# A change to a kernel

A Trainium2 kernel in raw Bass. Each change is traced through the code before it is run; then its result is given, and at the end why.

## The inputs

From the reference program:

~~~python
D_MODEL = 1024
BATCH = 1
SEQ = 1024
DEPTH = 1
DEC_BATCH = 8
DEC_SEQ = 4
PAST_LEN = 4096
PAGE_SIZE = 128
HEAD_DIM = 64
ATT_WIDTH = D_MODEL // 2
ATT_HEADS = ATT_WIDTH // HEAD_DIM
ATT_BRANCHES = ((128, 1), (512, 4), (2048, 16))
ATT_WINDOW = max(w for w, _ in ATT_BRANCHES)
ATT_SCALE = HEAD_DIM ** -0.5
HGRN_WIDTH = D_MODEL // 2
HGRN_DK = 128
HGRN_DV = 128
HGRN_HEADS = HGRN_WIDTH // HGRN_DK
HGRN_CHUNK = 64
MIX_WIDTH = ATT_WIDTH + HGRN_WIDTH
IN_SPLITS = (ATT_WIDTH, ATT_WIDTH, ATT_WIDTH, HGRN_WIDTH, HGRN_WIDTH, HGRN_WIDTH, HGRN_WIDTH)
IN_COLS = sum(IN_SPLITS)
N_KEYS = 128
N_EXPERTS = N_KEYS * N_KEYS
PEER_HEADS = 8
PEER_DKEY = 256
PEER_TOPK = 16
PEER_BLOCK = 128
EPS = 1e-6
kernel_name = "hybrid_dilated_attn_hgrn2_peer_step"
_drawn_inputs = setup_inputs
def setup_inputs(seed: int = 0) -> dict:
    key = jax.random.key(seed)
    ks = jax.random.split(key, 20)
    f32 = jnp.float32
    win_buf = min(ATT_WINDOW, PAST_LEN)
    nrm = lambda k, shape, s: jax.random.normal(k, shape, f32) * s
    return {
        "x_prompt": nrm(ks[0], (BATCH, SEQ, D_MODEL), 1.0),
        "x_sample": nrm(ks[1], (DEC_BATCH, DEC_SEQ, D_MODEL), 1.0),
        "cache_k_win": nrm(ks[2], (DEPTH, DEC_BATCH, win_buf, ATT_HEADS, HEAD_DIM), 1.0),
        "cache_v_win": nrm(ks[3], (DEPTH, DEC_BATCH, win_buf, ATT_HEADS, HEAD_DIM), 1.0),
        "state_hgrn": nrm(ks[4], (DEPTH, DEC_BATCH, HGRN_HEADS, HGRN_DK, HGRN_DV), 0.5),
        "norm1_w": 1.0 + nrm(ks[5], (DEPTH, D_MODEL), 0.02),
        "w_in": nrm(ks[6], (DEPTH, D_MODEL, IN_COLS), D_MODEL ** -0.5),
        "hgrn_norm_w": 1.0 + nrm(ks[7], (DEPTH, HGRN_DV), 0.02),
        "hgrn_lb_logits": nrm(ks[8], (DEPTH + 1, HGRN_WIDTH), 0.1),
        "w_out": nrm(ks[9], (DEPTH, MIX_WIDTH, D_MODEL), MIX_WIDTH ** -0.5),
        "norm2_w": 1.0 + nrm(ks[10], (DEPTH, D_MODEL), 0.02),
        "peer_wq": nrm(ks[11], (DEPTH, D_MODEL, PEER_HEADS * PEER_DKEY), D_MODEL ** -0.5),
        "peer_sub_keys": nrm(ks[12], (DEPTH, PEER_HEADS, 2, N_KEYS, PEER_DKEY // 2), (PEER_DKEY // 2) ** -0.5),
        "peer_u": nrm(ks[13], (DEPTH, N_EXPERTS, D_MODEL), D_MODEL ** -0.5),
        "peer_v": nrm(ks[14], (DEPTH, N_EXPERTS, D_MODEL), 0.5),
        "norm_f_w": 1.0 + nrm(ks[15], (D_MODEL,), 0.02),
    }
def setup_inputs(seed=0):
    import zlib
    import numpy as np
    out = dict(_drawn_inputs(seed))
    spreads = {}
    factors = {}
    for name, (base, spread) in spreads.items():
        noise = np.random.default_rng([zlib.crc32(name.encode()), seed]).standard_normal(out[name].shape)
        drawn = base * np.exp(spread * noise) if base else spread * noise
        out[name] = __import__('jax').numpy.asarray(drawn.astype(out[name].dtype))
    for name, factor in factors.items():
        out[name] = (out[name] * factor).astype(out[name].dtype)
    return out
~~~

## The kernel

This version passes the check below. Parts that the changes do not touch are left out, as marked.

~~~python
from contextlib import ExitStack
import concourse.bass as bass
from concourse import mybir
F32 = mybir.dt.float32
F16 = mybir.dt.float16
I32 = mybir.dt.int32
U32 = mybir.dt.uint32
ALU = mybir.AluOpType
ACT = mybir.ActivationFunctionType
AX = mybir.AxisListType
P = 128
D = 1024
# ... lines 13 to 15 left out
NS = SB * ST
T = SEQ + NS
TT = SEQ // P
# ... lines 19 to 25 left out
PH, PK, TOPK = 8, 128, 16
LOWEST = -3.0e38
# ... lines 28 to 40 left out
ROWS = 2 * P
TD = T - ROWS
# ... lines 43 to 55 left out
SHIFT = (NB - ST) // 4
# ... lines 57 to 60 left out
def load_expert(sp, x, slots, e, k, loaded):
    v, acts, gates = slots
    sp.dma_start(v[:, k, :], x["experts"][e * PK:(e + 1) * PK, D:2 * D]).then_inc(loaded[k], 16)
    sp.dma_start(acts[:, k, :], x["acts"][e]).then_inc(loaded[k], 16)
    sp.dma_start(gates[:, k, :], x["gates"][e]).then_inc(loaded[k], 16)
def shift_window(sp, x, n, windows_shifted):
    name, b, quarter = ("k", "v")[n % 2], n // 8, n // 2 % 4
    at0, at1 = quarter * SHIFT, (quarter + 1) * SHIFT
    sp.dma_start(x[f"{name}_win_sample"][b, at0:at1, :],
                 x[f"cache_{name}"][b, at0 + ST:at1 + ST, :]).then_inc(windows_shifted, 16)
SHIFTS_IN, SHIFTS_ATTEND = 12, 36
class Rows:
    def __init__(self, nc, c, m, x, half, name):
        sem = lambda n: c.enter_context(nc.semaphore(f"{name}_{n}"))
        self.half, self.table = half, x["experts"]
        self.slots, self.sums, self.row = m["row_slots"], m["row_sums"], m["x_row"]
        self.index, self.weight = m["row_index"], m["row_weight"]
# ... lines 78 to 87 left out
    def dot(self, dve, k):
# ... lines 89 to 94 left out
        dve.tensor_tensor_reduce(self.slots[:, s, 0:D], self.slots[:, s, 0:D], self.row, 1.0, 0.0,
                                 ALU.mult, ALU.add, self.dots[:, s:s + 1]).then_inc(self.dot_ready, 1)
    def scale(self, act, k):
# ... lines 98 to 103 left out
        act.activation(self.scaled[:, s:s + 1], self.acts[:, s:s + 1], ACT.Copy,
                       scale=self.weight[:, self.half, k:k + 1]).then_inc(self.scale_ready, 1)
    def add(self, dve, k):
# ... lines 107 to 111 left out
        dve.scalar_tensor_tensor(out=total, in0=self.slots[:, s, D:2 * D], scalar=self.scaled[:, s:s + 1], in1=total,
                                 op0=ALU.mult, op1=ALU.add).then_inc(self.row_added, 1)
# ... lines 114 to 155 left out
def project_in(nc, x, m, kv_out, windows_shifted):
    psum, xn, feat, at = m["psum"], m["xn"], m["feat"], m["at"]
    parts = xn.bitcast(F16).rearrange("p c (k t) -> p c k t", k=2)
    with ExitStack() as c:
# ... lines 160 to 190 left out
        def _(sp):
# ... lines 192 to 207 left out
        def _(pool):
# ... lines 209 to 213 left out
            pool.iota(m["io16"].bitcast(I32), pattern=[[1, 16]], base=0, channel_multiplier=0).then_inc(consts_ready, 1)
            pool.memset(m["eps"], EPS).then_inc(consts_ready, 1)
            pool.wait_ge(consts_ready, 5)
            pool.tensor_copy(m["io16"], m["io16"].bitcast(I32)).then_inc(consts_ready, 1)
            pool.wait_ge(consts_ready, 6)
        @block.scalar
        def _(act):
# ... lines 221 to 234 left out
            for q in range(DC):
                act.wait_ge(x_scaled, q + 1)
                act.copy(parts[:, q, 0, :], sq[:, q % 2, :]).then_inc(x_hi_ready, 1)
# ... lines 238 to 245 left out
        def _(pe):
# ... lines 247 to 271 left out
            for i in range(2):
                for p in range(2):
                    pe.wait_ge(w_lo_ready, (5 + i) * 2 + p + 1)
                    n0 = (2 * i + p) * 9
                    for t in range(9):
                        rows = P if t < TT else NS
                        pe.wait_ge(tile_free, n0 + t + 1)
                        for q in range(DC):
                            for w_part, x_part in PRODUCTS:
                                last = pe.matmul(psum[0:rows, 6 + (n0 + t) % 2, 0:256],
                                                 parts[:, q, x_part, t * P:t * P + rows], w_parts[:, p, w_part, q, :],
# ... lines 283 to 288 left out
        def _(dve):
# ... lines 290 to 299 left out
            def x_low_part(q):
                dve.wait_ge(x_hi_ready, q + 1)
                dve.tensor_tensor(parts[:, q, 1, :], sq[:, q % 2, :], parts[:, q, 0, :],
# ... lines 303 to 340 left out
def attend_prompt(nc, x, m, kv_out, windows_shifted):
    psum, at, arena = m["psum"], m["at"], m["arena"]
    with ExitStack() as c:
# ... lines 344 to 355 left out
        assert word <= WORDS
# ... lines 357 to 370 left out
        PAIRS = 2
        BLOCKS = PAIRS * 2 * TT
        TILES = PAIRS * TT
        tile = [n // 2 % TT for n in range(BLOCKS)]
        pieces = [1 if i < 4 else 2 for i in tile]
        before = [sum(pieces[:n]) for n in range(BLOCKS + 1)]
        PIECES = before[-1]
        SPARE = 4
        @block.sync
        def _(sp):
# ... lines 381 to 386 left out
        def _(pool):
# ... lines 388 to 393 left out
        def _(pe):
            with pe.Fori(0, H // 2 // PAIRS) as turns:
                def scores(n):
                    pair, half, i = n // (2 * TT), n % 2, tile[n]
                    r = slice(64 * half, 64 * half + 64)
# ... lines 399 to 410 left out
                def turn(n):
                    i = tile[n]
                    pe.wait_ge(exp_ready, turns * BLOCKS + n + 1)
                    for b in range(pieces[n]):
                        pe.wait_ge(piece_copied, turns * PIECES + before[n] + b + SPARE - 1)
                        for k in range(4 * b, min(i + 1, 4 * b + 4)):
                            last = pe.transpose(psum[:, 4 + (before[n] + b) % 2, (k % 4) * P:(k % 4 + 1) * P],
                                                probs[:, n % 2, k * P:(k + 1) * P], m["ident"])
                        last.then_inc(piece_ready, 1)
                def values(n):
                    pair, half, i = n // (2 * TT), n % 2, tile[n]
                    pe.wait_ge(piece_copied, turns * PIECES + before[n + 1] + SPARE)
                    pe.sem_inc(settled["pe"], 1)
                    pe.wait_ge(out_copied, turns * TILES + n // 2 + 1)
                    pe.sem_inc(settled["pe"], 1)
                    for k in range(i + 1):
                        last = pe.matmul(psum[:, 6 + n // 2 % 2, 64 * half:64 * half + 64],
                                         turned[:, n % 2, k * P:(k + 1) * P],
                                         arena[:, bass.ds(V0 + k * 512 + turns * (PAIRS * P) + pair * P + 64 * half, 64)],
                                         start=k == 0, stop=k == i)
                    last.then_inc(values_ready, 1)
                def turn_out(t):
                    pe.wait_ge(out_scaled, turns * TILES + t + 1)
# ... lines 434 to 444 left out
                turn_out(TILES - 1)
        @block.vector
        def _(dve):
            dve.sem_inc(scores_read, 2)
            dve.wait_ge(bias_loaded, 16)
            with dve.Fori(0, H // 2 // PAIRS) as turns:
                def add_bias(n):
# ... lines 452 to 454 left out
                    dve.wait_ge(piece_copied, turns * PIECES + SPARE + (before[n - 1] if n else -pieces[-1]))
                    dve.sem_inc(settled["dve"], 1)
                    scores = psum[:, 2 * (n % 2):2 * (n % 2) + 2, :].rearrange("p a b -> p (a b)")
                    dve.tensor_tensor_reduce(probs[:, n % 2, 0:width], scores[:, 0:width],
                                             bias[:, SEQ - width:SEQ], 1.0, LOWEST, ALU.add, ALU.max,
# ... lines 460 to 463 left out
                def scale_out(t):
# ... lines 465 to 468 left out
                    dve.tensor_tensor(out_tok[:, t % 2, :].rearrange("p (h d) -> p h d", h=2),
                                      psum[:, 6 + t % 2, 0:P].rearrange("p (h d) -> p h d", h=2),
                                      inv[:, t % 2, :].unsqueeze(2).broadcast_to([P, 2, 64]),
# ... lines 472 to 476 left out
                scale_out(TILES - 1)
        @block.scalar
        def _(act):
# ... lines 480 to 482 left out
            with act.Fori(0, H // 2 // PAIRS) as turns:
# ... lines 484 to 489 left out
                def copy_pieces(n):
# ... lines 491 to 493 left out
                    for b in range(pieces[n]):
                        s, e = 512 * b, min(width, 512 * b + 512)
                        act.wait_ge(piece_ready, turns * PIECES + before[n] + b + 1)
                        act.copy(turned[:, n % 2, s:e],
                                 psum[:, 4 + (before[n] + b) % 2, 0:e - s]).then_inc(piece_copied, 1)
                def copy_out(t):
                    pair, i = divmod(t, TT)
                    act.wait_ge(out_turned, turns * TILES + t + 1)
# ... lines 502 to 511 left out
                copy_out(TILES - 2)
                copy_out(TILES - 1)
def hgrn(nc, x, m, windows_shifted):
    psum, at, feat, mix, hi = m["psum"], m["at"], m["feat"], m["mix"], m["hi"]
    GT = 4 * T
    with ExitStack() as c:
# ... lines 518 to 531 left out
        assert word <= WORDS, word
# ... lines 533 to 556 left out
        def _(sp):
# ... lines 558 to 568 left out
        def _(act):
# ... lines 570 to 591 left out
        def _(pe):
# ... lines 593 to 603 left out
            def pairs_and_updates(t):
                tok = slice(t * P, (t + 1) * P)
# ... lines 606 to 611 left out
                for j in range(4):
                    if t >= 1:
                        pe.wait_ge(update_read, G * (4 * t + j - 3))
                    rows = slice(CH * j, CH * j + CH)
# ... lines 616 to 638 left out
            tok = slice(SEQ, T)
# ... lines 640 to 656 left out
            for n in range(2 * G):
                g, half = divmod(n, 2)
# ... lines 659 to 662 left out
                last = pe.matmul(psum[:, 4 + n % 4, :].rearrange("p (b v) -> p b v", b=4),
                                 k_tok[0:NS, TT, g * P:(g + 1) * P],
                                 hi_only[:, 4 * half:4 * half + 4, g * P:(g + 1) * P], start=True, stop=True)
# ... lines 666 to 682 left out
        def _(dve):
# ... lines 684 to 687 left out
            for g in range(G):
                dve.tensor_tensor(eq[:, g, 0:SEQ].rearrange("p (n c) -> p n c", c=CH), chunks[:, g],
                                  chunks[:, g, :, mid:mid + 1].broadcast_to([P, NCH, CH]), ALU.subtract)
                dve.tensor_tensor(eq[:, g, SEQ:T].rearrange("p (n c) -> p n c", c=ST), chunks_s[:, g],
                                  chunks_s[:, g, :, mid_s:mid_s + 1].broadcast_to([P, SB, ST]), ALU.subtract)
# ... lines 693 to 697 left out
            dve.tensor_tensor(carry[:, :, 1:NCH], ends[:, :, 0:NCH - 1], chunks[:, :, 1:NCH, mid], ALU.add)
# ... lines 699 to 714 left out
            for t in range(TT):
# ... lines 716 to 718 left out
                dve.tensor_tensor(masked, psum[:, 2, :].rearrange("p (g t) -> p g t", g=G),
                                  causal.unsqueeze(1).broadcast_to([P, G, P]), ALU.mult).then_inc(masked_ready, 1)
                for j in range(4):
# ... lines 722 to 726 left out
                    for g in range(G):
                        dve.scalar_tensor_tensor(out=sum_state[:, (n + 1) % 2, g, :], in0=sum_state[:, n % 2, g, :],
                                                 scalar=carry[:, g, n:n + 1], in1=psum[:, 4 + j, g * P:(g + 1) * P],
                                                 op0=ALU.mult, op1=ALU.add).then_inc(update_read, 1)
# ... lines 731 to 739 left out
            dve.tensor_tensor(masked[0:NS, :, 0:NS], psum[0:NS, 2, 0:P].rearrange("p (g t) -> p g t", g=G),
                              causal_s[0:NS].unsqueeze(1).broadcast_to([NS, G, NS]), ALU.mult).then_inc(masked_ready, 1)
            dve.tensor_tensor(state_s, state_s, carry_s[:, 0].unsqueeze(3).broadcast_to([P, G, SB, P]), ALU.mult)
# ... lines 743 to 748 left out
            for n in range(2 * G):
                g, half = divmod(n, 2)
                dve.wait_ge(update_ready, NCH + n + 1)
                dve.tensor_tensor(state_s[:, g, 4 * half:4 * half + 4, :], state_s[:, g, 4 * half:4 * half + 4, :],
                                  psum[:, 4 + n % 4, :].rearrange("p (b v) -> p b v", b=4),
                                  ALU.add).then_inc(update_read, 1)
            dve.drain()
            dve.tensor_tensor(state_s, state_s, carry_s[:, 1].unsqueeze(3).broadcast_to([P, G, SB, P]), ALU.mult)
            dve.drain().then_inc(step_dve, 1)
            dve.tensor_tensor(eq, mix[:, 4:8, :], mix[:, 4:8, :], ALU.mult)
            for g in range(G):
                dve.tensor_copy(masked[:, g, :], m["ident"][:, 32 * g:32 * g + 1].broadcast_to([P, P]))
# ... lines 761 to 764 left out
            dve.tensor_scalar(mean.rearrange("p (k n) -> p k n", k=NSL), psum[:, 4:4 + NSL, 0:SL], 1.0 / DK, EPS,
                              ALU.mult, ALU.add)
# ... lines 767 to 775 left out
def attend_sample(nc, x, m):
# ... lines 777 to 779 left out
    with ExitStack() as c:
# ... lines 781 to 792 left out
        assert word + 4 * NKEY + KT * 512 <= WORDS
# ... lines 794 to 798 left out
        assert word <= F0 + 8 * T
# ... lines 800 to 818 left out
        def _(sp):
# ... lines 820 to 842 left out
        def _(pool):
# ... lines 844 to 846 left out
        def _(pe):
            def scores(b):
                rows = slice(32 * (b % ROUND), 32 * (b % ROUND) + 32)
# ... lines 850 to 891 left out
        def _(dve):
            dve.wait_ge(zeroed, 1)
            for h in range(H):
                r = slice(64 * (h % 2), 64 * (h % 2) + 64)
# ... lines 896 to 904 left out
            dve.tensor_tensor(lbt[:, 3, :], lbt[:, 1, :], lbt[:, 2, :], ALU.add)
# ... lines 906 to 910 left out
            dve.tensor_scalar(lbt[:, 6, :], lbt[:, 5, :], -1.0, 1.0, ALU.mult, ALU.add)
            dve.drain()
            dve.wait_ge(decay_act, 2)
            for g in range(G):
                dve.tensor_scalar(f[:, g, :], f[:, g, :], lbt[:, 6, g:g + 1], lbt[:, 5, g:g + 1], ALU.mult, ALU.add)
            dve.drain()
            dve.tensor_scalar(k, f, -1.0, 1.0, ALU.mult, ALU.add)
            dve.drain().then_inc(decay_dve, 1)
            def sum_decays():
                dve.wait_ge(decay_act, 3)
                for g in range(G):
                    dve.tensor_tensor_scan(f[:, g, :], resets, f[:, g, :], 0.0, ALU.mult, ALU.add)
                dve.drain()
            def add_bias(r):
                dve.wait_ge(keys_used, ROUND * r + ROUND)
                scores = psum[:, 2 * r:2 * r + 2, :].rearrange("p a b -> p (a b)")
                dve.tensor_tensor_reduce(probs[:, r, :], scores[:, 0:NCOL], bias[:, r, :], 1.0, LOWEST,
                                         ALU.add, ALU.max, top[:, r, :])
# ... lines 929 to 936 left out
            def write_out(r):
# ... lines 938 to 942 left out
                new = slice(SEQ + ROUND * ST * r, SEQ + ROUND * ST * (r + 1))
                for h in range(H):
                    rows, q = slice(64 * (h % 2), 64 * (h % 2) + 64), h // 2
# ... lines 946 to 957 left out
        def _(act):
# ... lines 959 to 982 left out
def project_out(nc, x, m):
# ... lines 984 to 986 left out
    HALVES = 2 * PH
    def tile_of(part, rows_part, t, b):
# ... lines 989 to 991 left out
        return part[:, 4 * b:4 * b + 4, (t - 2) * P:(t - 2) * P + cols]
    with ExitStack() as c:
# ... lines 994 to 1010 left out
        assert word <= XD0 and DC * T + DC * D + 2 * D >= 9 * HALVES * PK
# ... lines 1012 to 1035 left out
        def _(sp):
# ... lines 1037 to 1062 left out
            with sp.Fori(1, PH) as i:
# ... lines 1064 to 1067 left out
            store_scores(PH - 1)
            for p in range(2):
                sp.wait_ge(h_stored[p], 16 * (5 - p))
            sp.wait_ge(stored, 16 * PH)
            sp.wait_ge(row_stored, 32)
        @block.gpsimd
        def _(pool):
# ... lines 1075 to 1077 left out
        def _(pe):
# ... lines 1079 to 1104 left out
            def product(i, p):
                pe.wait_ge(wq_lo_ready, i * 2 + p + 1)
                pe.wait_ge(query_copied, i * 2 + p + 1)
                for q in range(DC):
                    for w, xs, rows_xs in ((wq_hi, x_hi, x_hi_rows), (wq_hi, x_lo, x_lo_rows), (wq_lo, x_hi, x_hi_rows)):
                        first = q == 0 and w is wq_hi and xs is x_hi
                        end = q == DC - 1 and w is wq_lo
                        pe.matmul(psum[:, 3 * (p % 2), 0:ROWS], w[:, p % 2, q, :], rows_xs[:, q, :], start=first, stop=end)
                        for s in range(2):
                            last = pe.matmul(psum[:, 3 * (p % 2) + 1 + s, 0:SLD], w[:, p % 2, q, :],
                                             xs[:, q, s * SLD:(s + 1) * SLD], start=first, stop=end)
# ... lines 1116 to 1131 left out
            with pe.Fori(0, PH - 1) as i:
# ... lines 1133 to 1135 left out
            product(PH - 1, 1)
            score(PH - 1, 0)
            score(PH - 1, 1)
        @block.vector
        def _(dve):
# ... lines 1141 to 1150 left out
            for t in range(9):
# ... lines 1152 to 1156 left out
                dve.tensor_tensor(h_tile[0:rows, t % 2, :], x_tile[0:rows, t % 2, :],
                                  psum[0:rows, 2 * (t % 2):2 * (t % 2) + 2, :].rearrange("p a b -> p (a b)"),
                                  ALU.add).then_inc(added, 1)
# ... lines 1160 to 1199 left out
            with dve.Fori(0, PH - 1) as i:
                for p in range(2):
                    copies(i, p, True)
            for p in range(2):
                copies(PH - 1, p, False)
        @block.scalar
        def _(act):
# ... lines 1207 to 1214 left out
                for b in range(2):
                    last = act.copy(tile_of(x_hi, x_hi_rows, t, b),
                                    psum[:, 4 + 2 * (t % 2) + b, :].rearrange("p (a b) -> p a b", a=4)[:, :, 0:rows])
                last.then_inc(hi_ready, 1)
                act.drain()
            with act.Fori(0, PH) as i:
                for p in range(2):
                    act.wait_ge(wq_loaded[p], i * 16 + 16)
# ... lines 1223 to 1248 stand in the diff
    psum, at = m["psum"], m["at"]
    x_hi, x_lo = m["x_hi"], m["x_lo"]
    UNITS, TICKS = gate_units(), tick_steps()
    units_at = lambda n: [u for u in UNITS if u["step"] == n]
    before_tile = {u["tile"]: u["group"] for u in reversed(UNITS)}
    after_tile = {u["tile"]: u["group"] + u["groups"] for u in UNITS}
    order = {tile: j for j, tile in enumerate([TT] + list(range(2, TT)))}
    STORES = 4
    with ExitStack() as c:
        sem = lambda n: c.enter_context(nc.semaphore(n))
        word = 0
        gates = at(word, PK, P); word += PK * P
        top_in = at(word, 2 * PH, PK); one_hot0 = at(word, P, 16); word += 2048
        sums = at(word, PH, 256); one_hot1 = at(word, P, 16); word += 2048
        val = at(word, 16, 16); word += 256
        idx = at(word, 16, 16).bitcast(U32); word += 256
        idx_f = at(word, 16, 16); word += 256
        best = at(word, PH, 16); word += P
        best_i = at(word, P).bitcast(U32); word += P
        parts_i = at(word, 2, P).bitcast(U32); word += 2 * P
        parts = at(word, 2, P); word += 2 * P
        picks = at(word, 3, P); word += 3 * P
        gate = at(word, PH, 16); word += P
        den = at(word, 2, PH); word += 2 * PH
# ... lines 1273 to 1281 left out
        acts = at(word, 2, TD); word += 2 * TD
        assert word <= XD0, word
# ... lines 1284 to 1298 left out
        picks_turned = sem("picks_turned")
# ... lines 1300 to 1304 left out
        gates_copied = sem("gates_copied")
        gates_stored = sem("gates_stored")
        sums_cleared = sem("row_sums_cleared")
        block = c.enter_context(nc.Block())
        @block.sync
        def _(sp):
            def load_u(e):
                sp.dma_start(u[:, e % 2, :], x["u_feat"][e]).then_inc(u_loaded[e % 2], 16)
            def load_scores(j):
# ... lines 1314 to 1328 stand in the diff
            sp.dma_start(rows_of.row, x["normed"][0]).then_inc(rows_of.row_loaded, 16)
            for n in range(PK):
                if n + 2 < PK:
                    sp.wait_ge(lo_ready, n + 1)
                    load_u(n + 2)
                for j in range(1, len(TILES)):
                    if n == TOP_STEPS[j - 1][-1]:
# ... lines 1336 to 1346 stand in the diff
                    k = n - (PK - 4)
                    for i in range(2):
                        if k == 0:
                            sp.wait_ge(acts_stored[i], 16 * ((PK - 4) // 2))
                    load_expert(sp, x, slots, k, k, expert_loaded)
            for i in range(2):
                sp.wait_ge(acts_stored[i], 16 * (PK // 2))
        @block.gpsimd
        def _(pool):
# ... lines 1356 to 1360 left out
            def first_hots(unit):
                if unit["before"] > 0:
                    pool.wait_ge(gates_ready, unit["before"])
                pool.wait_ge(picks_copied, order[unit["tile"]] + 1)
                for i in range(4 * unit["groups"]):
                    token = unit["token"] + i
                    last = pool.tensor_scalar(hots[:, unit["buffer"], i, 0, :], iota, turned[:, 0, token:token + 1], None,
                                              ALU.is_equal)
# ... lines 1369 to 1371 left out
            for n in range(PK):
                for unit in units_at(n + 1):
# ... lines 1374 to 1382 left out
        def _(pe):
# ... lines 1384 to 1397 left out
            def turn_picks(tile):
                rows = NS if tile == TT else P
                pe.wait_ge(picks_ready, order[tile] + 1)
                if before_tile[tile] > 0:
                    pe.wait_ge(gates_copied, before_tile[tile])
                for k in range(3):
                    last = pe.transpose(psum[:, 6, k * P:k * P + rows], picks[0:rows, k, :],
                                        m["ident"][0:rows, 0:rows])
                last.then_inc(picks_turned, 1)
            def gate_group(unit, j):
                g = unit["group"] + j
                pe.wait_ge(low_hots_ready, g + 1)
                pe.wait_ge(first_hots_ready, g + 1)
                if g >= 2:
                    pe.wait_ge(gates_copied, g - 1)
                pe.wait_ge(picks_copied, order[unit["tile"]] + 1)
                for i in range(4):
                    row = hots[:, unit["buffer"], 4 * j + i]
# ... lines 1416 to 1419 left out
            for n in range(PK):
                def between(q):
                    for tile, turn_at in zip(TILES, TURN_STEPS):
                        if turn_at == n and q == 1:
                            turn_picks(tile)
                    for unit in units_at(n):
                        if 5 <= q < 5 + unit["groups"]:
# ... lines 1427 to 1429 left out
        def _(dve):
            def low_part(n):
                p = n % 2
                dve.wait_ge(hi_ready, n + 1)
                dve.scalar_tensor_tensor(out=flat(u_lo[:, p]), in0=u[:, p, :], scalar=W_SCALE,
                                         in1=flat(u_hi[:, p]), op0=ALU.mult, op1=ALU.subtract).then_inc(lo_ready, 1)
            def pieces(j):
                tile = TILES[j]
# ... lines 1438 to 1450 stand in the diff
                        dve.max(best[r, i, first:first + 8], sums[r, i, :])
                    dve.drain()
                def sum_places(first):
# ... lines 1454 to 1472 stand in the diff
                                      both[:, :, 0, :].unsqueeze(3).broadcast_to([rows, PH, 16, 16]),
# ... lines 1474 to 1515 stand in the diff
                    share = den[r, 1, :].unsqueeze(2).broadcast_to([rows, PH, 16])
                    if tile < 2:
                        dve.tensor_tensor(m["row_weight"][:, tile, :].rearrange("p (h k) -> p h k", h=PH), gate, share,
                                          ALU.mult)
                        dve.scalar_tensor_tensor(out=picks[:, 2, :], in0=picks[:, 0, :], scalar=float(PK),
                                                 in1=picks[:, 1, :], op0=ALU.mult, op1=ALU.add)
                        dve.drain()
                        dve.tensor_copy(m["row_index"][:, tile, :], picks[:, 2, :])
                        dve.drain().then_inc(rows_picked, 1)
# ... lines 1525 to 1532 stand in the diff
                dve.wait_ge(picks_turned, order[tile] + 1)
                if before_tile[tile] > 0:
                    dve.wait_ge(first_hots_ready, before_tile[tile])
                    dve.wait_ge(low_hots_ready, before_tile[tile])
                dve.tensor_copy(turned[:, 0:3, r], psum[:, 6, 0:3 * P].rearrange("p (k t) -> p k t", k=3)[:, :, r])
                dve.drain()
                dve.tensor_copy(gate_hi16[:, r], turned[:, 2, r])
# ... lines 1540 to 1550 left out
            def hot_unit(unit):
                if unit["before"] > 0:
                    dve.wait_ge(gates_ready, unit["before"])
                for i in range(4 * unit["groups"]):
                    token = unit["token"] + i
                    last = dve.tensor_scalar(hots[:, unit["buffer"], i, 1, :], iota, turned[:, 1, token:token + 1],
                                             turned[:, 3, token:token + 1], ALU.is_equal, ALU.mult)
# ... lines 1558 to 1562 left out
            for n in range(PK):
                if n + 1 < PK:
                    low_part(n + 1)
                for tile, turn_at in zip(TILES, TURN_STEPS):
                    if turn_at == n:
                        copy_picks(tile)
                for unit in units_at(n + 1):
                    hot_unit(unit)
                for k in (TICKS[n - 1] if n else []):
                    rows_of.add(dve, k)
                for j in range(len(TILES)):
                    for at_step, piece in zip(TOP_STEPS[j], pieces(j)):
# ... lines 1575 to 1578 left out
            for k in TICKS[PK - 1]:
                rows_of.add(dve, k)
            dve.wait_ge(rows_of.row_added, P)
        @block.scalar
        def _(act):
# ... lines 1584 to 1588 left out
            def low_hots(unit):
                act.wait_ge(picks_copied, order[unit["tile"]] + 1)
                for i in range(4 * unit["groups"]):
                    token = unit["token"] + i
                    if i % 4 == 0:
                        act.wait_ge(hots_ready, unit["group"] + i // 4 + 1)
                    last = act.activation(hots[:, unit["buffer"], i, 2, :], hots[:, unit["buffer"], i, 1, :], ACT.Copy,
                                          scale=turned[:, 4, token:token + 1])
                    if i % 4 == 3:
                        last.then_inc(low_hots_ready, 1)
            def copy_gates(unit):
                for j in range(unit["groups"]):
                    g, token = unit["group"] + j, unit["token"] + 4 * j
                    act.wait_ge(gates_ready, g + 1)
                    if token == 0 and g > 0:
# ... lines 1604 to 1609 stand in the diff
                    high_part(n + 1)
                for unit in units_at(n + 1):
                    low_hots(unit)
                for unit in units_at(n):
                    copy_gates(unit)
                act.wait_ge(u_done, n + 1)
                if n >= 2:
                    act.wait_ge(acts_stored[n % 2], 16 * (n // 2))
# ... lines 1618 to 1620 left out
                for j in range(len(TILES)):
                    if TOP_STEPS[j][EXP_PIECE] == n:
                        rows = NS if TILES[j] == TT else P
# ... lines 1624 to 1627 left out
def expert_outputs(nc, x, m, windows_shifted, loaded):
    psum, at = m["psum"], m["at"]
    GROUPS = PK // PER
    with ExitStack() as c:
        sem = lambda n: c.enter_context(nc.semaphore(n))
        v, acts, gates = slots = expert_slots(at)
        h_tile = at(0, 9, D)
        word = PER * (D + 2 * TD)
        assert 9 * D <= word
        y_sum = at(word, DC, TD); word += DC * TD
        prod = at(word, 2, TD); word += 2 * TD
# ... lines 1639 to 1647 left out
        h_hi, h_lo = halves(2 * PER, TD), halves(2 * PER, TD)
        v_hi, v_lo = halves(2 * PER, D), halves(2 * PER, D)
        junk = at(word, D); word += D
        assert word <= DOT0, word
# ... lines 1652 to 1669 left out
        def _(sp):
# ... lines 1671 to 1686 left out
        def _(pool):
# ... lines 1688 to 1691 left out
        def _(pe):
# ... lines 1693 to 1708 left out
            for t in range(2, 9):
                rows = P if t < TT else NS
                at0 = (t - 2) * P
                if t >= 4:
                    pe.wait_ge(summed, t - 1)
                for q in range(DC):
                    last = pe.transpose(psum[0:rows, 2 * (t % 2) + q // 4, (q % 4) * P:(q % 4 + 1) * P],
                                        y_sum[:, q, at0:at0 + rows], m["ident"])
                last.then_inc(turned, 1)
        @block.vector
        def _(dve):
            def multiply(e):
# ... lines 1721 to 1724 left out
                dve.scalar_tensor_tensor(out=prod[:, e % 2, :], in0=acts[:, k, :], scalar=H_SCALE,
                                         in1=gates[:, k, :], op0=ALU.mult, op1=ALU.mult).then_inc(prod_ready, 1)
# ... lines 1727 to 1736 left out
            def add_chunk(n):
# ... lines 1738 to 1740 left out
                dve.tensor_tensor(y, y, psum[:, b:b + 2, 0:SLD], ALU.add).then_inc(chunk_added, 1)
# ... lines 1742 to 1745 left out
            for g in range(GROUPS):
                for k in range(PER):
# ... lines 1748 to 1751 left out
                    if tick >= 1:
                        rows_of.add(dve, tick - 1)
# ... lines 1754 to 1758 left out
            rows_of.add(dve, P - 1)
# ... lines 1760 to 1769 left out
            for t in range(9):
# ... lines 1771 to 1773 left out
                if t < 2:
                    dve.tensor_tensor(y_tile[:, t, :], m["row_sums"][:, t, :], h_tile[:, t, :], ALU.add).then_inc(summed, 1)
                else:
                    dve.wait_ge(turned, t - 1)
                    dve.scalar_tensor_tensor(out=y_tile[0:rows, t % 4, :],
                                             in0=psum[0:rows, 2 * (t % 2):2 * (t % 2) + 2, :].rearrange("p a b -> p (a b)"),
                                             scalar=1.0 / H_SCALE, in1=h_tile[0:rows, t, :],
                                             op0=ALU.mult, op1=ALU.add).then_inc(summed, 1)
# ... lines 1782 to 1785 left out
        def _(act):
# ... lines 1787 to 1813 left out
def key_positions():
    import numpy as np
    far = np.arange(0, NB - NRECENT).reshape(-1, 16)[:, :ST].reshape(-1)
    assert len(far) == NSPARSE
    return np.concatenate([far, np.arange(NB - NRECENT, NB)])
def sample_bias():
# ... lines 1820 to 1826 left out
    rows = np.concatenate([np.broadcast_to(cached, (SB, ST, NKEY)), new.reshape(SB, ST, NS)], 2)
    rows = np.broadcast_to(rows[:, None], (SB, H, ST, NCOL)).reshape(2, P, NCOL)
    return rows.transpose(1, 0, 2).astype(np.float32)
def hgrn_constants():
# ... lines 1831 to 1835 left out
    return {
        "resets": np.broadcast_to(resets, (P, T)).astype(np.float32),
        "causal": same(slice(0, P)).astype(np.float32),
        "causal_s": same(slice(SEQ, T)).astype(np.float32),
        "only": (np.arange(NS)[:, None] // ST == np.arange(SB)[None, :]).astype(np.float32),
    }
def kernel(**inputs):
# ... lines 1843 to 1853 left out
    arrays = {
# ... lines 1855 to 1865 left out
        "norm2": np.broadcast_to(a["norm2_w"][0], (P, D)),
        "norm_f": np.broadcast_to(a["norm_f_w"], (P, D)),
        "wq": a["peer_wq"][0].reshape(DC, P, 2 * PH, P).transpose(2, 1, 0, 3),
        "sub_keys": a["peer_sub_keys"][0].reshape(2 * PH, PK, P).transpose(2, 0, 1),
# ... lines 1870 to 1886 left out
    scratch = {"h": (T, D), "scores": (P, 9, 2 * PH * PK), "acts": (PK, P, TD), "gates": (PK, P, TD),
# ... lines 1888 to 1907 left out
~~~

## The check

Each version is built for the chip and then run in the instruction-level simulator with its race detector on. The run must end, and the outputs must be finite and agree with the reference within bounds. A version can fail by a data race, a semaphore race, a deadlock, NaN or inf, wrong values, a read of memory that it has not written, or a refusal by the build. The simulator fills memory that was never written with NaN and refuses most reads of bytes that still belong to an earlier tile.

## Change 1, to the kernel above

~~~diff
--- before.py
+++ after.py
@@ -1223,26 +1223,32 @@
                     act.sem_inc(settled["act"], 1)
                     act.wait_ge(query_copied, i * 2 + p + 1)
                     act.mul(wq_hi[:, p], wq[:, p], W_SCALE).then_inc(wq_hi_ready, 1)
+TILES = [0, TT] + list(range(2, TT)) + [1]
+PIECES = 23
+EXP_PIECE = 15
+def piece_steps():
+    spread = lambda first, counts: [first + i for i, n in enumerate(counts) for _ in range(n)]
+    calm = [2, 1, 1, 2, 1, 1, 2, 1, 1, 2, 1, 1, 2, 3, 2]
+    found = [spread(0, [3] * 7 + [2]), spread(9, [3] * 7 + [2]), spread(18, [2, 3, 3, 3, 3, 3, 3, 3])]
+    found += [spread(w - 1, calm) for w in (28, 44, 60, 76, 92)]
+    found.append(spread(108, [2, 1, 1, 2, 1, 1, 2, 1, 1, 2, 1, 1, 2, 2, 3]))
+    assert all(len(f) == PIECES for f in found)
+    return found
+TOP_STEPS = piece_steps()
+TURN_STEPS = [None, 18] + [w + 14 for w in (12, 28, 44, 60, 76, 92)] + [None]
 def gate_units():
-    units, group, at_unit = [], 0, 0
-    for tile, first in [(TT, 26)] + [(t, 16 * t + 1) for t in range(2, TT)]:
-        rows = NS if tile == TT else P
-        for u, token in enumerate(range(0, rows, 12)):
-            groups = min(12, rows - token) // 4
-            before = units[-2]["group"] + units[-2]["groups"] if at_unit >= 2 else 0
-            units.append({"tile": tile, "step": first + u, "token": token, "group": group, "groups": groups,
-                          "buffer": at_unit % 2, "before": before, "last": token + 4 * groups == rows})
-            group += groups
-            at_unit += 1
+    units, group = [], 0
+    for tile, first in [(TT, 20)] + [(t, 16 * t - 4) for t in range(2, TT)]:
+        rows, token, step = NS if tile == TT else P, 0, first
+        while token < rows:
+            groups = min((3, 3, 2)[(step - first) % 3], (rows - token) // 4)
+            before = units[-2]["group"] + units[-2]["groups"] if len(units) >= 2 else 0
+            units.append({"tile": tile, "step": step, "token": token, "group": group, "groups": groups,
+                          "buffer": len(units) % 2, "before": before, "last": token + 4 * groups == rows})
+            group, token, step = group + groups, token + 4 * groups, step + 1
     return units
-TILES = [0, 1, TT] + list(range(2, TT))
-TOP_STEPS = [[0, 1, 1, 2, 2, 3, 3, 4, 5, 5, 6, 7], [8, 9, 9, 10, 10, 11, 11, 12, 13, 13, 14, 15],
-             [16, 16, 17, 17, 18, 18, 19, 20, 20, 21, 22, 23], [24, 25, 25, 26, 26, 27, 27, 28, 28, 29, 30, 30]] +\
-            [[16 * b + s for s in (0, 1, 2, 3, 4, 5, 6, 7, 8, 9, 10, 11)] for b in range(2, 7)]
-EXP_PIECE = 8
-TURN_STEPS = [None, None, 24, 31] + [16 * b + 13 for b in range(2, 7)]
 def tick_steps():
-    steps = [n for n in range(16, 112)] + [n // 2 for n in range(224, 256)]
+    steps = [n for n in range(9, 119)] + [n // 2 for n in range(238, 256)]
     assert len(steps) == P
     return [[k for k, at in enumerate(steps) if at == n] for n in range(PK)]
 def expert_inputs(nc, x, m, expert_loaded):
@@ -1314,15 +1320,6 @@
                 if j >= 1:
                     sp.wait_ge(top_used, j)
                 sp.dma_start(top_in, x["scores"][:, TILES[j]]).then_inc(top_loaded, 16)
-            def store_gates(tile, part):
-                if tile == TT:
-                    sp.dma_start(x["gates"][:, :, TD - NS:TD].rearrange("a p n -> p a n"), gates[:, :, 0:NS])\
-                      .then_inc(gates_stored, 16)
-                else:
-                    at0 = (tile - 2) * P
-                    some = slice(part * PK // STORES, (part + 1) * PK // STORES)
-                    sp.dma_start(x["gates"][some, :, at0:at0 + P].rearrange("a p n -> p a n"), gates[:, some, :])\
-                      .then_inc(gates_stored, 16)
             load_u(0)
             load_u(1)
             load_scores(0)
@@ -1336,11 +1333,6 @@
                         load_scores(j)
                 sp.wait_ge(gelu_done, n + 1)
                 sp.dma_start(x["acts"][n], acts[:, n % 2, :]).then_inc(acts_stored[n % 2], 16)
-                for unit in units_at(n):
-                    if unit["last"]:
-                        sp.wait_ge(gates_copied, after_tile[unit["tile"]])
-                        for part in range(1 if unit["tile"] == TT else STORES):
-                            store_gates(unit["tile"], part)
                 if n == PK - 4:
                     sp.wait_ge(gates_stored, 16 * (1 + 6 * STORES))
                 if n >= PK - 4:
@@ -1438,13 +1430,17 @@
                 rows = NS if tile == TT else P
                 r = slice(0, rows)
                 where = best_i.rearrange("p (h k) -> p h k", h=PH)
-                def key_greatest(first):
-                    for i in range(2 * PH):
+                def key_greatest(first, half):
+                    for i in range(half * PH, half * PH + PH):
                         dve.max(val[r, i, first:first + 8], top_in[r, i, :])
                     dve.drain()
-                def key_places(first):
-                    for i in range(2 * PH):
+                def key_places(first, half):
+                    for i in range(half * PH, half * PH + PH):
                         dve.max_index(idx[r, i, first:first + 8], val[r, i, first:first + 8], top_in[r, i, :])
+                    dve.drain()
+                def strike_keys(half):
+                    for i in range(half * PH, half * PH + PH):
+                        dve.match_replace(top_in[r, i, :], val[r, i, 0:8], top_in[r, i, :], LOWEST)
                     dve.drain()
                 def sum_greatest(first):
                     for i in range(PH):
@@ -1454,19 +1450,13 @@
                     for i in range(PH):
                         dve.max_index(where[r, i, first:first + 8], best[r, i, first:first + 8], sums[r, i, :])
                     dve.drain()
+                def strike_sums():
+                    for i in range(PH):
+                        dve.match_replace(sums[r, i, :], best[r, i, 0:8], sums[r, i, :], LOWEST)
+                    dve.drain()
                 def first_eight():
                     dve.wait_ge(top_loaded, 16 * j + 16)
-                    key_greatest(0)
-                def first_places():
-                    key_places(0)
-                def strike_first():
-                    for i in range(2 * PH):
-                        dve.match_replace(top_in[r, i, :], val[r, i, 0:8], top_in[r, i, :], LOWEST)
-                    dve.drain()
-                def next_eight():
-                    key_greatest(8)
-                def next_places():
-                    key_places(8)
+                    key_greatest(0, 0)
                 def add_pairs():
                     both = val[r].rearrange("p (h f) k -> p h f k", f=2)
                     dve.tensor_tensor(sums[r].rearrange("p h (a b) -> p h a b", a=16),
@@ -1474,42 +1464,35 @@
                                       both[:, :, 1, :].unsqueeze(2).broadcast_to([rows, PH, 16, 16]), ALU.add)
                     dve.tensor_copy(idx_f[r], idx[r])
                     dve.drain()
-                def sums_first():
-                    sum_greatest(0)
-                    sum_places(0)
-                def sums_next():
-                    for i in range(PH):
-                        dve.match_replace(sums[r, i, :], best[r, i, 0:8], sums[r, i, :], LOWEST)
-                    dve.drain()
-                    sum_greatest(8)
-                def places_to_parts():
-                    sum_places(8)
+                def last_places():
                     dve.tensor_tensor(gate[r], best[r], best[r, :, 0:1].broadcast_to([rows, PH, 16]),
                                       ALU.subtract).then_inc(gate_ready, 1)
+                    sum_places(8)
+                def places_to_parts():
                     dve.tensor_scalar(parts_i[r, 0, :], best_i[r], 4, None, ALU.logical_shift_right)
                     dve.tensor_scalar(parts_i[r, 1, :], best_i[r], 15, None, ALU.bitwise_and)
                     dve.drain()
                     dve.tensor_copy(parts[r], parts_i[r])
                     dve.drain()
-                def one_hots():
-                    for k, hot in enumerate((one_hot0, one_hot1)):
-                        dve.tensor_tensor(hot[r], parts[r, k, :].unsqueeze(2).broadcast_to([rows, P, 16]),
-                                          m["io16"][r].unsqueeze(1).broadcast_to([rows, P, 16]), ALU.is_equal)
+                def one_hot(k):
+                    hot = (one_hot0, one_hot1)[k]
+                    dve.tensor_tensor(hot[r], parts[r, k, :].unsqueeze(2).broadcast_to([rows, P, 16]),
+                                      m["io16"][r].unsqueeze(1).broadcast_to([rows, P, 16]), ALU.is_equal)
                     dve.drain()
-                def select_indices():
+                def select_indices(k):
                     index = idx_f[r].rearrange("p (h f) k -> p h f k", f=2)
-                    for k, hot in enumerate((one_hot0, one_hot1)):
-                        o = hot[r].rearrange("p (h k) j -> p h k j", h=PH)
-                        dve.tensor_tensor(o, o, index[:, :, k, :].unsqueeze(2).broadcast_to([rows, PH, 16, 16]),
-                                          ALU.mult)
+                    o = (one_hot0, one_hot1)[k][r].rearrange("p (h k) j -> p h k j", h=PH)
+                    dve.tensor_tensor(o, o, index[:, :, k, :].unsqueeze(2).broadcast_to([rows, PH, 16, 16]), ALU.mult)
+                    dve.drain()
+                def first_parts():
+                    if order.get(tile, 0) >= 1:
+                        dve.wait_ge(picks_turned, order[tile])
+                    dve.tensor_reduce(picks[r, 0, :], one_hot0[r], AX.X, ALU.add)
                     dve.drain()
                 def picks_and_gates():
                     dve.wait_ge(exp_done, j + 1)
                     dve.tensor_reduce(den[r, 0, :], gate[r], AX.X, ALU.add)
-                    if order.get(tile, 0) >= 1:
-                        dve.wait_ge(picks_turned, order[tile])
-                    for k, hot in enumerate((one_hot0, one_hot1)):
-                        dve.tensor_reduce(picks[r, k, :], hot[r], AX.X, ALU.add)
+                    dve.tensor_reduce(picks[r, 1, :], one_hot1[r], AX.X, ALU.add)
                     dve.drain().then_inc(top_used, 1)
                     dve.reciprocal(den[r, 1, :], den[r, 0, :])
                     dve.drain()
@@ -1525,8 +1508,12 @@
                     else:
                         dve.tensor_tensor(picks[r, 2, :].rearrange("p (h k) -> p h k", h=PH), gate[r], share, ALU.mult)
                         dve.drain().then_inc(picks_ready, 1)
-                return (first_eight, first_places, strike_first, next_eight, next_places, add_pairs, sums_first,
-                        sums_next, places_to_parts, one_hots, select_indices, picks_and_gates)
+                return (first_eight, lambda: key_greatest(0, 1), lambda: key_places(0, 0), lambda: key_places(0, 1),
+                        lambda: strike_keys(0), lambda: strike_keys(1), lambda: key_greatest(8, 0),
+                        lambda: key_greatest(8, 1), lambda: key_places(8, 0), lambda: key_places(8, 1), add_pairs,
+                        lambda: sum_greatest(0), lambda: sum_places(0), strike_sums, lambda: sum_greatest(8),
+                        last_places, places_to_parts, lambda: one_hot(0), lambda: one_hot(1),
+                        lambda: select_indices(0), lambda: select_indices(1), first_parts, picks_and_gates)
             def copy_picks(tile):
                 rows = NS if tile == TT else P
                 r = slice(0, rows)
@@ -1604,6 +1591,19 @@
                         act.wait_ge(gates_stored, 16 * (1 + STORES * (order[unit["tile"]] - 1)))
                     act.copy(gates[:, :, token:token + 4].rearrange("p a t -> p t a"),
                              psum[:, 6 + g % 2, :].rearrange("p (t a) -> p t a", t=4)).then_inc(gates_copied, 1)
+                if unit["last"]:
+                    act.wait_ge(gates_copied, after_tile[unit["tile"]])
+                    for part in range(1 if unit["tile"] == TT else STORES):
+                        store_gates(unit["tile"], part)
+            def store_gates(tile, part):
+                if tile == TT:
+                    act.dma_start(x["gates"][:, :, TD - NS:TD].rearrange("a p n -> p a n"), gates[:, :, 0:NS])\
+                      .then_inc(gates_stored, 16)
+                else:
+                    at0 = (tile - 2) * P
+                    some = slice(part * PK // STORES, (part + 1) * PK // STORES)
+                    act.dma_start(x["gates"][some, :, at0:at0 + P].rearrange("a p n -> p a n"), gates[:, some, :])\
+                      .then_inc(gates_stored, 16)
             high_part(0)
             for n in range(PK):
                 if n + 1 < PK:
~~~

### Trace

**Step 1. The diff in order.**
- Module tables: `TILES` becomes [0, TT, 2..7, 1]. There are 23 pieces per tile, `EXP_PIECE` is 15, and `TOP_STEPS`, `TURN_STEPS`, `gate_units` and `tick_steps` are new.
- sync: `store_gates` and the `gates_copied` wait leave SP.
- vector: the pieces are split by half or by k (`top_in`, `val`, `idx`, `sums`, `best_i`, `one_hot0/1`, `picks`), and `gate_ready` and the `picks_turned` wait move.
- scalar: `store_gates` is issued from ACT inside `copy_gates`, on `gates_stored`.

**Step 2. Table sizes.** `spread(0,[3]*7+[2])` gives 23 entries on steps 0..7. The next covers 9..16, and [2,3×7] covers 18..25. `calm` sums to 23 over 15 steps: 27..41, 43..57, 59..73, 75..89, 91..105. The last list also sums to 23, on 108..122. That is 9 lists for 9 tiles. `TURN_STEPS` = [None,18,26,42,58,74,90,106,None], also 9. Each turn comes after its tile's last piece (16, 25, 41, ..., 105). Ticks: 9..118 is 110, and 238..255 halved is 18 (119..127 twice each), which totals 128. The assertions hold. `PIECES` in `attend_prompt` is a local name and does not collide.

**Step 3. Gate units.** TT has 8 groups, 3+3+2 on steps 20, 21, 22. Tile 2 starts at 28 and needs 32 groups: four rounds of 8 fill 28..39. Tile 7 takes 108..119. Group numbers run 0..7, 8..39, ..., 168..199. `before` is still the end of the unit two back. For the second unit of tile 2 (group 11), `units[-2]` is TT's third unit (group 6, 2 groups), so `before` is 8, and that unit used the same buffer parity. A unit holds at most 12 tokens, as before. PE accepts `5 <= q < 5 + groups`, so q is at most 7 = DC-1.

**Step 4. Can a turn overwrite bank 6 or `turned` too early?** `turn_picks(3)` at step 42 waits `gates_copied` 40, and tile 2's last copy is ACT step 39. `copy_picks` waits `first_hots_ready` and `low_hots_ready` 40 before rewriting `turned`. `gate_group` waits `picks_copied` before writing bank 6 again. Closed.

**Step 5. Piece order and index 15.** The tuple is: 0,1 greatest; 2,3 places; 4,5 strike; 6,7 greatest(8); 8,9 places(8); 10 `add_pairs`; 11 `sum_greatest(0)`; 12 `sum_places(0)`; 13 `strike_sums`; 14 `sum_greatest(8)`; 15 `last_places`; 16 parts; 17,18 hots; 19,20 select; 21 `first_parts`; 22 picks. `gate_ready` sits in piece 15, matching `EXP_PIECE`. The gate subtraction now precedes `sum_places(8)`, but it reads `best`, drained in piece 14. The Trainium skill's VectorE page says a same-engine read after write needs a semaphore or intervening op rather than the implicit flush; every dependent pair here has an explicit `dve.drain()` between, as in each new helper. Halves 0..7 and 8..15 cover all 16 rows of `top_in`.

**Step 6. Aliases.** `one_hot0` shares bytes with `top_in`. It is written at piece 17, after the last `top_in` read at piece 9. It is last read in `first_parts`, drained, and only then does piece 22 raise `top_used`. SP loads the next scores after `wait_ge(top_used, j)`. `one_hot1` shares with `sums`, whose last read is piece 15, two pieces before its write at 18. `idx_f` is written at 10 and read at 19, 20. Nothing between 15 and 22 touches `gate` except ACT's exponential, and `exp_done` is waited on before the first read.

**Step 7. Does tile 1, now last, overwrite `picks` under a PE transpose?** It is absent from `order`, so `order.get(1, 0)` gives 0 and no wait in `first_parts`. The reads at risk are tile 7's transposes at PE step 106. On VectorE, `copy_picks(7)` at step 106 executed `wait_ge(picks_turned, 6 + 1)`, and tile 1's write comes at step 122. That wait covers it. For tile 2, `first_parts` waits `picks_turned` 1, and `picks[1]` and `picks[2]` follow in piece 22. TT follows tile 0, whose picks PE never reads.

**Step 8. Exponential against picks, for a cycle.** Piece 15 falls on steps 5, 14, 23, 38, ..., 119, and piece 22 on 7, 16, 25, 41, ..., 122. The exponential is always at an earlier ACT step. ACT reaches it after `u_done` n+1, whose low parts VectorE made in step n-1. No cycle.

**Step 9. Score loads.** SP at n = 7 waits `top_used` 1, which VectorE raises at its step 7; first use of the data is step 9. At n = 105 it waits 8, with use at 108. VectorE needs nothing SP has yet to issue in that step.

**Step 10. Stores from ACT.** The removed SP wait `gates_copied` reappears on ACT as `wait_ge(gates_copied, after_tile[...])`, so the DMA reads completed copies. TT: wait 8, one DMA, 16. Tile 2's first copy at step 28 waits 16·(1+0) = 16; tile 3 at 44 waits 80; tile 7 at 108 waits 16·21 = 336. At every such wait all issued DMAs are counted in full, so partial increments from a later DMA cannot satisfy it. The DMA page permits plain copies from ACT. `store_gates` is defined below `copy_gates` but before the loop calls it.

**Step 11. Expert preloads.** SP at n = 124 waits 16·25 = 400, raised by stores issued at ACT step 119. With `PER` apparently 4 (value unprinted), the slots take 4·(1024+1600) = 10496 words, inside the 16384 of `gates`. Tile 1's late pieces use words from 16384 up, so running to step 122 does not collide.

**Step 12. Row gathers for half 0.** Tile 0's `rows_picked` arrives at step 7, ticks begin at 9. The second increment moves from step 15 to 122. Would a gather waiting for 2 hang? The wait is in left-out lines and cannot be settled. Tile 1 writes `row_index[:, 1]` and `row_weight[:, 1]`, disjoint from half 0's columns. The next phase's half 1 comes after this block ends.

**Step 13. Weighing.** No printed line shows a fault. The riskiest new access is tile 1's unguarded write of `picks`, closed by `dve.wait_ge(picks_turned, order[tile] + 1)` in `copy_picks(7)`. The remaining doubt is the unseen `rows_picked` threshold. The forecast is that the version passes.

Verdict before the run: it passes the check (chance of passing: 84 in 100).

### Result

The version passed the check. It also gave the right result on a Trainium2 chip.

## Why change 1 passed

A near version deadlocked:

~~~text
DeadlockException: Deadlock detected!
simulate(): machine quiescent with 17 timeline(s) still parked — deadlock:
  core 0 I-18041: parked on SemWait { wait: SyncWait { sync_type: semaphore, id: 195, ant_name: Some("picks_turned"), wait_mode: sem_ge_imm, wait_value: Some(2), wait_reg: None }, receive_overhead_ns: 11 }
  core 0 I-21159: parked on SemWait { wait: SyncWait { sync_type: semaphore, id: 185, ant_name: Some("u_product_done"), wait_mode: sem_ge_imm, wait_value: Some(27), wait_reg: None }, receive_overhead_ns: 4 }
[cut]
~~~

From that version to this one:

~~~diff
--- before.py
+++ after.py
@@ -1230,5 +1230,5 @@
     spread = lambda first, counts: [first + i for i, n in enumerate(counts) for _ in range(n)]
     calm = [2, 1, 1, 2, 1, 1, 2, 1, 1, 2, 1, 1, 2, 3, 2]
-    found = [spread(0, [3] * 7 + [2]), spread(9, [3] * 7 + [2]), spread(18, [2, 3, 2, 2, 2, 3, 3, 3, 3])]
+    found = [spread(0, [3] * 7 + [2]), spread(9, [3] * 7 + [2]), spread(18, [2, 3, 3, 3, 3, 3, 3, 3])]
     found += [spread(w - 1, calm) for w in (28, 44, 60, 76, 92)]
     found.append(spread(108, [2, 1, 1, 2, 1, 1, 2, 1, 1, 2, 1, 1, 2, 2, 3]))
~~~

The place most easily broken is the order inside one vector step. There `copy_picks(tile)` runs before that step's pieces and waits `picks_turned` at `order[tile] + 1`. PE signals it only after `picks_ready` at the same value, which the tile's last piece, `picks_and_gates`, raises. So that piece must fall on a step before the tile's `TURN_STEPS` entry.

`spread(18, [2, 3, 3, 3, 3, 3, 3, 3])` puts tile 2's 23 pieces on steps 18 to 25, and its turn is at 26. The near version's nine counts also sum to 23 but end on step 26. At that step VectorE enters `copy_picks(2)` and waits for `picks_turned` 2. PE in `turn_picks(2)` waits for `picks_ready` 2, whose increment stands behind VectorE's wait.

The message shows `picks_turned` with `wait_value: Some(2)`. The parked wait for `u_product_done` 27 fits PE stuck inside step 26, counting from 0. The `picks_ready` wait is not among the printed lines, so that half of the cycle is likely, from the code. The builder's assertion tests only the count of 23, which both lists meet.

The deciding rule, that the last piece must precede the turn step, comes from the code. The chip run confirms only the passing version; the near version on a chip is not run.

The trace in hindsight. The forecast was right. Step 2 decided it: it placed the third list on 18..25 against a turn at 26, and the others' last pieces on 16, 41 and so on to 105, all before their turns. It did not say why a shared step would hang, and step 13 named the write of `picks` as riskiest instead of this one-step margin.

Step 6 is false in "two pieces before its write at 18": the last read of `sums` is in piece 15, three pieces earlier, with two between. The conclusion stands.

Step 11 guessed `PER`, and step 12 left the `rows_picked` threshold open because its wait is left out. The pass settles that neither stops this version.

To carry over. When per-step schedule tables are redrawn, compare each tile's last producing step with the step of its consumer, and check which comes first inside a shared step. A table whose counts sum correctly can still end one step too late and deadlock.
